# Two-layer trunk with window attention, gated recurrence, memory attention, squared-ReLU MLPs

A Trainium2 kernel in Tile, and a series of changes to it. Each change is traced through the code, then its result is given.

The kernel keeps 512 tokens transposed in `xall` in SBUF and runs an attention layer and a gated-recurrence layer, each with memory attention and an MLP, then a final norm. Weight tiles stream in on `nc.sync`; the scalar and vector engines split each into a high and a low float32r part, and `mm3` sums three matmuls per product in PSUM. The MLP uses a seven-product block scheme: `Quad` forms sums from its four weight blocks, `activations` forms the matching sums of activations, and `seven` adds the products in PSUM banks. Left and right pools open and close as stacks, so attention, recurrence and MLP buffers share the same bytes. Tracked tile accesses produce the semaphores, and each tag's `bufs` limits how many of its tiles are live at once.

## The inputs

The reference program's inputs, by name, type and shape:

~~~text
x: float32 [1, 512, 1024]
mem: float32 [1, 256, 1024]
positions: int32 [1, 512]
mix_norm: float32 [2, 1024]
mlp_norm: float32 [2, 1024]
mem_norm: float32 [1024]
final_norm: float32 [1024]
w_mem_kv: float32 [2, 1024, 1024]
w_out: float32 [2, 1536, 1024]
w_up: float32 [2, 1024, 4096]
w_down: float32 [2, 4096, 1024]
attn_w_in: float32 [1, 1024, 2048]
attn_sinks: float32 [1, 16]
lru_w_in: float32 [1, 1024, 2560]
lru_conv_w: float32 [1, 4, 1024]
lru_conv_b: float32 [1, 1024]
lru_wa: float32 [1, 2, 8, 128, 128]
lru_ba: float32 [1, 2, 1024]
lru_wx: float32 [1, 2, 8, 128, 128]
lru_bx: float32 [1, 2, 1024]
lru_lambda: float32 [1, 2, 1024]
~~~

## The kernel

This version passes the check below.

~~~python
from contextlib import ExitStack
import numpy as np
import concourse.bass as bass
import concourse.tile as tile
from concourse import mybir
from concourse._compat import with_exitstack
F32 = mybir.dt.float32
F32R = mybir.dt.float32r
I32 = mybir.dt.int32
AF = mybir.ActivationFunctionType
ALU = mybir.AluOpType
AX = mybir.AxisListType.X
PSUM = bass.MemoryType.PSUM
EPS = 1e-6
NEG = -1e30
S = 512
M = 256
D = 1024
KD = D // 128
NT = S // 128
MAGIC = 12582912.0
TWO_PI = 2.0 * np.pi
PI_BELOW = 3.141592
N_WTS = 208
C_MIX, C_MLP, C_MEM, C_FIN = 0, 16, 32, 40
C_CW, C_CB, C_BA, C_BX, C_LAM = 48, 80, 88, 104, 120
C_FREQ, C_SIGN, C_HPI, C_END = 136, 137, 138, 139
AHEAD_W = 250
AHEAD_E = 300
AHEAD_R = 60
AHEAD_T = 60
RAWS = 9
FIN_AT = 5
PRODUCTS = (1, 6, 7, 5, 3, 2, 4)
def two_pi_parts():
    parts, rest = [], TWO_PI
    for _ in range(3):
        e = np.floor(np.log2(rest)) - 6
        p = np.floor(rest / 2.0 ** e) * 2.0 ** e
        parts.append(float(p))
        rest -= p
    parts.append(float(np.float32(rest)))
    return parts
@with_exitstack
def trunk(ctx: ExitStack, tc, xT_d, memT_d, wts_d, cols_d, ident_d, mask_d, pos_d, sink_d, outT_d, out_d, order):
    nc = tc.nc
    V, A, T = nc.vector, nc.scalar, nc.tensor
    const = ctx.enter_context(tc.tile_pool(name="const", bufs=1))
    wp = ctx.enter_context(tc.tile_pool(name="wp", bufs=4))
    P = nc.gpsimd
    st = ctx.enter_context(tc.tile_pool(name="st", bufs=2))
    pad = ctx.enter_context(tc.tile_pool(name="pad", bufs=1, side="right"))
    pad.tile([128, 8], F32, name="pad")
    ps_m = ctx.enter_context(tc.tile_pool(name="ps_m", bufs=3, space=PSUM))
    ps_a = ctx.enter_context(tc.tile_pool(name="ps_a", bufs=2, space=PSUM))
    cols = const.tile([128, C_END], F32, name="cols")
    ident = const.tile([128, 128], F32, name="ident")
    ones = const.tile([128, 128], F32, name="ones")
    mask = const.tile([128, 384], F32, name="mask")
    sink = const.tile([128, 16], F32, name="sink")
    nsink = const.tile([128, 16], F32, name="nsink")
    m_bc = const.tile([128, M], F32, name="m_bc")
    m_col = const.tile([128, 2], F32, name="m_col")
    xall = const.tile([128, KD, S], F32, name="xT")
    xT = [xall[:, c] for c in range(KD)]
    def ahead(n):
        return tc.high_priority(offset=n)
    def col(i):
        return cols[:, i:i + 1]
    fetched = []
    def load_w(*key):
        if fetched:
            return split_w(*fetched.pop(0), key)
        return split_w(*fetch_w(), key)
    def fetch_w(pool=None):
        raw = (pool or wp).tile([128, 1024], F32, tag="raw", name="raw", bufs=RAWS if pool else 2)
        nc.sync.dma_start(out=raw, in_=wts_d[fetch_n[0]])
        fetch_n[0] += 1
        return (raw,)
    fetch_n = [0]
    def split_w(raw, key):
        order.append(key)
        h = wp.tile([128, 1024], F32R, tag="wh", name="wh")
        l = wp.tile([128, 1024], F32R, tag="wl", name="wl")
        with ahead(AHEAD_W):
            A.copy(out=h, in_=raw)
            V.tensor_tensor(out=l, in0=raw, in1=h.bitcast(F32), op=ALU.subtract)
        return h, l
    def mm3(out, lhsT, rhs, start, stop):
        T.matmul(out, lhsT=lhsT[0], rhs=rhs[0], start=start, stop=False)
        T.matmul(out, lhsT=lhsT[0], rhs=rhs[1], start=False, stop=False)
        T.matmul(out, lhsT=lhsT[1], rhs=rhs[0], start=False, stop=stop)
    def part(pair, *idx):
        return (pair[(slice(None), 0) + idx], pair[(slice(None), 1) + idx])
    def wcol(w, i, n=128):
        return (w[0][:, i * n:(i + 1) * n], w[1][:, i * n:(i + 1) * n])
    def tok(t):
        return slice(t * 128, (t + 1) * 128)
    def mtile(n=S, name="mm"):
        return ps_m.tile([128, n], F32, tag="mm", name=name)
    def split(dst, src):
        A.copy(out=dst[0], in_=src)
        V.tensor_tensor(out=dst[1], in0=src, in1=dst[0].bitcast(F32), op=ALU.subtract)
    def split_scaled(dst, src, g):
        A.activation(out=dst[0], in_=src, func=AF.Copy, scale=g)
        V.scalar_tensor_tensor(out=dst[1], in0=src, scalar=g, in1=dst[0].bitcast(F32),
                               op0=ALU.mult, op1=ALU.subtract)
    def add_square(acc, src, first):
        if first:
            A.activation(out=acc, in_=src, func=AF.Square)
        else:
            sq = st.tile([128, S], F32, tag="sq", name="sq")[:, :src.shape[-1]]
            A.activation(out=sq, in_=src, func=AF.Square)
            V.tensor_tensor(out=acc, in0=acc, in1=sq, op=ALU.add)
    def rstd_of(acc, n, bc, pool=None):
        with ahead(AHEAD_R):
            r = rstd_cols([acc], n)
            nt = n // 128
            dg = (pool or st).tile([128, 4, 128], F32, tag="dg" if pool else "sq", name="dg")
            for t in range(nt):
                V.tensor_scalar(out=dg[:, t, :], in0=ident, scalar1=r[:, t:t + 1], scalar2=None, op0=ALU.mult)
            pb = ps_a.tile([128, S], F32, tag="pv", name="ps_bc", bufs=1)
            T.matmul(pb[:, :n], lhsT=ones, rhs=dg[:, :nt, :].rearrange("p t c -> p (t c)"), start=True, stop=True)
            A.copy(out=bc, in_=pb[:, :n])
        return r
    def rstd_cols(accs, n):
        nt = n // 128
        ps = ps_a.tile([128, S], F32, tag="pv", name="ps_ss", bufs=1)
        for t in range(nt):
            for i, acc in enumerate(accs):
                T.matmul(ps[:, t:t + 1], lhsT=acc[:, tok(t)], rhs=ones[:, 0:1], start=i == 0, stop=i == len(accs) - 1)
        v = st.tile([128, 4], F32, tag="v", name="v")[:, :nt]
        q = st.tile([128, 4], F32, tag="q", name="q")[:, :nt]
        r = st.tile([128, 4], F32, tag="r", name="r")[:, :nt]
        V.tensor_scalar(out=v, in0=ps[:, :nt], scalar1=1.0 / D, scalar2=EPS, op0=ALU.mult, op1=ALU.add)
        A.activation(out=q, in_=v, func=AF.Sqrt)
        V.reciprocal(out=r, in_=q)
        V.scalar_tensor_tensor(out=q, in0=r, scalar=-0.5, in1=r, op0=ALU.mult, op1=ALU.mult)
        V.tensor_tensor(out=q, in0=q, in1=v, op=ALU.mult)
        V.scalar_tensor_tensor(out=r, in0=q, scalar=1.5, in1=r, op0=ALU.add, op1=ALU.mult)
        return r
    def norm_in(pool, gcol):
        h = []
        acc = st.tile([128, S], F32, tag="acc", name="acc", bufs=1)
        for c in range(KD):
            t = pool.tile([128, 2, S], F32R, tag="h", name="h", bufs=KD)
            split_scaled(part(t), xT[c], col(gcol + c))
            add_square(acc, xT[c], c == 0)
            h.append(t)
        bc = st.tile([128, S], F32, tag="bc", name="bc", bufs=1)
        return h, rstd_of(acc, S, bc), bc
    def norm_full(pool, gcol):
        acc = st.tile([128, S], F32, tag="acc", name="acc", bufs=1)
        for c in range(KD):
            add_square(acc, xT[c], c == 0)
        bc = st.tile([128, S], F32, tag="bc", name="bc", bufs=1)
        rstd_of(acc, S, bc)
        h = []
        for c in range(KD):
            x = st.tile([128, S], F32, tag="sq", name="xn")
            V.scalar_tensor_tensor(out=x, in0=xT[c], scalar=col(gcol + c), in1=bc, op0=ALU.mult, op1=ALU.mult)
            t = pool.tile([128, 2, S], F32R, tag="h", name="h", bufs=KD)
            split(part(t), x)
            h.append(t)
        return h
    def proj(w, h, name):
        ps = mtile(S, name)
        for k in range(KD):
            mm3(ps, wcol(w, k), part(h[k]), k == 0, k == KD - 1)
        return ps
    def add_x(c, ps, cut=slice(0, S)):
        with ahead(AHEAD_E):
            V.tensor_tensor(out=xT[c][:, cut], in0=xT[c][:, cut], in1=ps, op=ALU.add)
    def w_out_group(l, row, o):
        for n2 in range(4):
            w = load_w("o", f"w_out{l}", row, n2 * 256)
            for n in range(2):
                ps = mtile(S, "ps_o")
                for k in range(4):
                    mm3(ps, wcol(w, n * 4 + k), part(o[k]), k == 0, k == 3)
                add_x(n2 * 2 + n, ps)
    def load_mem(pool, bufs=KD):
        raws, hs = [], []
        for c in range(KD):
            raw = pool.tile([128, M], F32, tag="mraw", name="mraw", bufs=bufs)
            nc.sync.dma_start(out=raw, in_=memT_d[c])
            raws.append(raw)
        for c in range(KD):
            t = pool.tile([128, 2, M], F32R, tag="memH", name="memH", bufs=KD)
            split_scaled(part(t), raws[c], col(C_MEM + c))
            hs.append(t)
        return raws, hs
    def mkv_tiles(pool):
        return ([pool.tile([128, 2, M], F32R, tag="mkh", name="mkh", bufs=4) for _ in range(4)],
                [pool.tile([128, 2, S], F32R, tag="mvh", name="mvh", bufs=2) for _ in range(2)])
    def mem_kv(l, pool, memH, mkh, mvh, stats=None, after_load=lambda: None):
        for i in range(4):
            w = load_w("s", f"w_mem{l}", i * 128)
            after_load()
            ps = ps_a.tile([128, M], F32, tag=("sc", "pt")[i % 2], name="ps_mk")
            for k in range(KD):
                mm3(ps, wcol(w, k), part(memH[k]), k == 0, k == KD - 1)
            if i == 0 and stats:
                stats()
            t = pool.tile([128, M], F32, tag="mkf", name="mkf", bufs=2)
            with ahead(AHEAD_E):
                V.tensor_tensor(out=t, in0=ps, in1=m_bc, op=ALU.mult)
            split(part(mkh[i]), t)
        for i in range(2):
            ps = [mtile(256, "ps_mv") for _ in range(2)]
            for half in range(2):
                w = load_w("m", f"w_mem{l}", half * 512, 512 + i * 256)
                after_load()
                for t in range(2):
                    for k in range(4):
                        mm3(ps[t], part(memH[half * 4 + k], tok(t)), wcol(w, k, 256), half == 0 and k == 0,
                            half == 1 and k == 3)
            for t in range(2):
                with ahead(AHEAD_E):
                    split_scaled(part(mvh[t], slice(i * 256, (i + 1) * 256)), ps[t], m_col[:, t:t + 1])
    def mem_attn(pool, w_in, col0, mkh, mvh, h, bc, o, bufs=2):
        for hd in range(4):
            ps = proj(load_w("s", w_in, col0 + hd * 128), h, "ps_mq")
            q = pool.tile([128, 2, S], F32R, tag="mq", name="mq", bufs=2)
            if bc is None:
                split_scaled(part(q), ps, 128.0 ** -0.5)
            else:
                qf = pool.tile([128, S], F32, tag="mqf", name="mqf", bufs=2)
                V.scalar_tensor_tensor(out=qf, in0=ps, scalar=128.0 ** -0.5, in1=bc, op0=ALU.mult, op1=ALU.mult)
                split(part(q), qf)
            p = pool.tile([128, NT, M], F32, tag="mp", name="mp", bufs=2)
            nm = pool.tile([128, NT], F32, tag="mnm", name="mnm", bufs=2)
            sm = pool.tile([128, NT], F32, tag="msm", name="msm", bufs=2)
            for g in range(2):
                sc = ps_a.tile([128, 2, M], F32, tag="sc", name="sc")
                for t2 in range(2):
                    mm3(sc[:, t2, :], part(q, tok(g * 2 + t2)), part(mkh[hd]), True, True)
                V.tensor_reduce(out=nm[:, g * 2:g * 2 + 2], in_=sc, axis=AX, op=ALU.max, negate=True)
                for t2 in range(2):
                    t = g * 2 + t2
                    A.activation(out=p[:, t, :], in_=sc[:, t2, :], func=AF.Exp, bias=nm[:, t:t + 1], scale=1.0,
                                 accum_out=sm[:, t:t + 1])
            V.reciprocal(out=sm, in_=sm)
            for t in range(NT):
                A.activation(out=p[:, t, :], in_=p[:, t, :], func=AF.Copy, scale=sm[:, t:t + 1])
            op = ps_a.tile([128, S], F32, tag="pv", name="pv", bufs=1)
            for m in range(2):
                pt = ps_a.tile([128, S], F32, tag="pt", name="pt")
                for t in range(NT):
                    T.transpose(pt[:, tok(t)], p[:, t, tok(m)], ident)
                ptr = pool.tile([128, 2, S], F32R, tag="mpt", name="mpt", bufs=2)
                split(part(ptr), pt)
                mm3(op, part(mvh[m], tok(hd)), part(ptr), m == 0, m == 1)
            split(part(o[hd]), op)
    class Quad:
        def __init__(self, pool, mat, k0, n0, first=False):
            self.a, self.pool, self.first = {}, pool, first
            self.key = ("q", mat, k0, n0)
        def raw(self, i, j):
            if (i, j) not in self.a:
                t = fetch_w(None if (j == 0 if self.first else (i, j) == (0, 1)) else self.pool)[0]
                order.append(self.key + (i, j))
                self.a[i, j] = t
            return self.a[i, j]
        def operand(self, i):
            a = self.raw
            with ahead(AHEAD_W):
                if i == 1:
                    a(0, 0), a(1, 0), a(1, 1)
                    op = split_raw(a(0, 0))
                    V.tensor_tensor(out=a(0, 0), in0=a(0, 0), in1=a(1, 0), op=ALU.add)
                    self.n = self.pool.tile([128, 1024], F32, tag="raw", name="wsum")
                    V.tensor_tensor(out=self.n, in0=a(0, 0), in1=a(1, 1), op=ALU.add)
                elif i == 6:
                    op = split_raw(self.n)
                    a(0, 1)
                elif i == 7:
                    op = split_raw(a(0, 0))
                    V.tensor_tensor(out=a(1, 0), in0=a(1, 0), in1=a(1, 1), op=ALU.add)
                elif i == 5:
                    op = split_raw(a(1, 0))
                    V.tensor_tensor(out=self.n, in0=self.n, in1=a(0, 1), op=ALU.add)
                else:
                    op = split_raw({3: self.n, 2: a(0, 1), 4: a(1, 1)}[i])
            return op
    def split_raw(raw):
        h = wp.tile([128, 1024], F32R, tag="wh", name="wh")
        l = wp.tile([128, 1024], F32R, tag="wl", name="wl")
        A.copy(out=h, in_=raw)
        V.tensor_tensor(out=l, in0=raw, in1=h.bitcast(F32), op=ALU.subtract)
        return h, l
    def blocks_of(pool):
        b = {0: pool.tile([128, 4, 256], F32, tag="b0", name="b0", bufs=1)}
        for j in (1, 2):
            b[j] = pool.tile([128, 2, 4, 256], F32, tag=f"b{j}", name=f"b{j}", bufs=1)
            b[j * 10 + 1], b[j * 10 + 2] = b[j][:, 0], b[j][:, 1]
        return b
    def activations(pool, tag, b, bufs):
        def factor(i, fine=False):
            t = pool.tile([128, 2, 4, 256], F32R, tag=tag, name=tag, bufs=bufs)
            src = b[{1: 11, 6: 0, 7: 12, 5: 11, 3: 22, 2: 21, 4: 0}[i]]
            with ahead(AHEAD_T):
                if i == 4:
                    V.tensor_tensor(out=b[0], in0=b[0], in1=b[21], op=ALU.subtract)
                for k in (((0, 2), (2, 4)) if i == 1 else ((0, 4),)):
                    k = slice(*k)
                    h, l, x = t[:, 0, k], t[:, 1, k], src[:, k]
                    if i == 6:
                        A.activation(out=h, in_=x, func=AF.Copy, scale=-1.0)
                        V.scalar_tensor_tensor(out=l, in0=x, scalar=-1.0, in1=h.bitcast(F32), op0=ALU.mult,
                                               op1=ALU.subtract)
                    else:
                        split((h, l), x)
                if i == 1:
                    V.tensor_tensor(out=b[11], in0=b[11], in1=b[12], op=ALU.subtract)
                    V.tensor_tensor(out=b[0], in0=b[22], in1=b[11], op=ALU.add)
                    V.tensor_tensor(out=b[12], in0=b[22], in1=b[12], op=ALU.subtract)
            return t
        return factor
    def seven(quads, factor, taken):
        x, y, z = {}, {}, {}
        for i in PRODUCTS:
            t = factor(i)
            for q, w in enumerate(quads):
                wh, wl = w.operand(i)
                if i in (1, 2, 7):
                    {1: x, 2: y, 7: z}[i][q] = seven_bank()
                bank = (x if i in (1, 6, 5, 3) else y if i == 2 else z)[q]
                for p in range(2):
                    out = bank[:, p * 256:(p + 1) * 256]
                    for k in range(4):
                        c = slice((p * 4 + k) * 128, (p * 4 + k + 1) * 128)
                        first, last = i in (1, 2, 7) and p == 0 and k == 0, p == 1 and k == 3
                        T.matmul(out, lhsT=wh[:, c], rhs=t[:, 0, k], start=first, stop=False,
                                 skip_group_check=True)
                        T.matmul(out, lhsT=wh[:, c], rhs=t[:, 1, k], start=False, stop=False,
                                 skip_group_check=True)
                        T.matmul(out, lhsT=wl[:, c], rhs=t[:, 0, k], start=False, stop=last,
                                 skip_group_check=True)
                with ahead(AHEAD_E):
                    taken(q, i, bank.rearrange("p (a t) -> p a t", a=2))
    n_bank = [0]
    def seven_bank():
        n_bank[0] += 1
        if n_bank[0] % 5 < 3:
            return mtile(S, "ps_7")
        return ps_a.tile([128, S], F32, tag=("sc", "pt")[n_bank[0] % 2], name="ps_7")
    HALVES = (slice(0, 256), slice(256, 512))
    def mlp(l, extra=None):
        hpm = tc.tile_pool(name=f"hm{l}", bufs=7, side="right")
        hm = hpm.__enter__()
        with tc.tile_pool(name=f"raws{l}", bufs=RAWS) as rp, tc.tile_pool(name=f"mlp{l}", bufs=2) as up:
            b = blocks_of(up)
            acc = st.tile([128, S], F32, tag="acc", name="acc", bufs=1)
            for c in range(KD):
                add_square(acc, xT[c], c == 0)
            bc = st.tile([128, S], F32, tag="bc", name="bc", bufs=1)
            rstd_of(acc, S, bc)
            for c in range(KD):
                two = [a.rearrange("p (t s) -> p t s", t=2) for a in (xT[c], bc)]
                V.scalar_tensor_tensor(out=b[c % 2 + 1][:, :, c // 2], in0=two[0], scalar=col(C_MLP + 8 * l + c),
                                       in1=two[1], op0=ALU.mult, op1=ALU.mult)
            make = activations(hm, "h7", b, 7)
            h = {}
            def h_of(i):
                if i not in h:
                    h[i] = make(i)
                return h[i]
            def emit_up(g):
                if g == 0:
                    for i in PRODUCTS:
                        h_of(i)
                b.update(blocks_of(up))
                def taken(q, i, bank):
                    k = slice(q * 2, q * 2 + 2)
                    if i in (1, 6):
                        A.copy(out=b[{1: 11, 6: 21}[i]][:, k], in_=bank)
                    elif i == 5:
                        A.copy(out=b[22][:, k], in_=bank)
                        finish(22, k, zs[q], True)
                    elif i == 7:
                        zs[q] = bank
                    else:
                        finish({3: 12, 2: 11, 4: 21}[i], k, bank, i != 3)
                def finish(n, k, bank, more):
                    u = b[n][:, k]
                    if more:
                        V.tensor_tensor(out=u, in0=bank, in1=u, op=ALU.add)
                        bank = u
                    A.activation(out=u, in_=bank, func=AF.Relu, scale=1.0 if n < 20 else -1.0)
                    A.activation(out=u, in_=u, func=AF.Square)
                zs = {}
                seven([Quad(rp, f"w_up{l}", 0, g * 8 + q * 4, g + q == 0) for q in range(2)], h_of, taken)
            def emit_down(g):
                def taken(q, i, bank):
                    if i == 7:
                        zs[q] = bank
                    for n in {1: (11,), 6: (21,), 7: (), 5: (22, 220), 3: (12,), 2: (11,), 4: (21,)}[i]:
                        src = bank
                        if n == 220:
                            n, src = 22, zs[q]
                        i0 = q * 4 + n // 10 - 1
                        dst = xall[:, i0:i0 + 3:2, HALVES[n % 10 - 1]]
                        V.tensor_tensor(out=dst, in0=dst, in1=src, op=ALU.add if n < 20 else ALU.subtract)
                zs = {}
                seven([Quad(rp, f"w_down{l}", g * 1024, q * 4) for q in range(2)],
                      activations(up, "u7", b, 2), taken)
            def emit_last():
                with tc.tile_pool(name="last", bufs=4, side="right") as lp:
                    u = {}
                    for n in (11, 21, 12, 22):
                        u[n] = lp.tile([128, 2, 4, 256], F32R, tag="ul", name="ul")
                        for k in range(2):
                            k = slice(2 * k, 2 * k + 2)
                            split((u[n][:, 0, k], u[n][:, 1, k]), b[n][:, k])
                    def down(w, half):
                        ps = mtile(256, "ps_d")
                        for k in range(KD):
                            mm3(ps, wcol(w, k), part(u[(11, 21)[k % 2] + half], k // 2), k == 0, k == KD - 1)
                        return ps
                    acc = st.tile([128, S], F32, tag="acc", name="acc", bufs=1)
                    for c in range(5):
                        w = load_w("s", f"w_down{l}", c * 128, 3 * 1024)
                        for half in range(2):
                            add_x(c, down(w, half), HALVES[half])
                        add_square(acc, xT[c], c == 0)
                    w = [load_w("s", f"w_down{l}", c * 128, 3 * 1024) for c in (5, 6, 7)]
                    for half in range(2):
                        cut = HALVES[half]
                        for c in (5, 6, 7):
                            add_x(c, down(w[c - 5], half), cut)
                            if half == 0 or c < 7:
                                add_square(acc[:, cut], xT[c][:, cut], False)
                        if half == 0:
                            final_first(acc, lp)
                    final_rest(acc, lp)
            for g in range(4):
                emit_up(g)
                if g == 3:
                    hpm.__exit__(None, None, None)
                    if extra:
                        extra()
                if g == 3 and l == 1:
                    emit_last()
                else:
                    emit_down(g)
    def final_first(acc, pool):
        cut = slice(0, 256)
        bc = pool.tile([128, 256], F32, tag="bcf", name="bcf")
        rstd_of(acc[:, cut], 256, bc, pool)
        for c in range(KD):
            V.scalar_tensor_tensor(out=xT[c][:, cut], in0=xT[c][:, cut], scalar=col(C_FIN + c), in1=bc,
                                   op0=ALU.mult, op1=ALU.mult)
            nc.sync.dma_start(out=outT_d[c], in_=xT[c][:, cut])
    def final_rest(acc, pool):
        cut = slice(256, S)
        sq = pool.tile([128, 256], F32, tag="bcf", name="sq7")
        A.activation(out=sq, in_=xT[7][:, cut], func=AF.Square)
        turned = [ps_a.tile([128, S], F32, tag=t, name="ps_out") for t in ("sc", "pt", "sc", "pt")]
        r = None
        for c in range(KD):
            A.activation(out=xT[c][:, cut], in_=xT[c][:, cut], func=AF.Copy, scale=col(C_FIN + c))
            if c == FIN_AT:
                r = rstd_cols([acc[:, cut], sq], 256)
            for t in range(2):
                T.transpose(turned[t * 2 + c // 4][:, tok(c % 4)], xT[c][:, tok(2 + t)], ident)
        for i in range(4):
            t, d = i // 2, i % 2
            o = pool.tile([128, S], F32, tag="fo", name="fo", bufs=4)
            if d == 0:
                A.activation(out=o, in_=turned[i], func=AF.Copy, scale=r[:, t:t + 1])
            else:
                V.tensor_scalar(out=o, in0=turned[i], scalar1=r[:, t:t + 1], scalar2=None, op0=ALU.mult)
            (nc.scalar if d == 0 else nc.sync).dma_start(out=out_d[tok(t), d * S:(d + 1) * S], in_=o)
    nc.gpsimd.memset(ones, 1.0)
    warm = const.tile([128, 1], F32, name="warm")
    A.activation(out=warm, in_=ones[:, 0:1], func=AF.Sqrt)
    nc.sync.dma_start(out=cols, in_=cols_d)
    nc.scalar.dma_start(out=ident, in_=ident_d)
    h_pool = tc.tile_pool(name="hp0", bufs=KD)
    hp = h_pool.__enter__()
    rope_pool = tc.tile_pool(name="ropet", bufs=2)
    rpt = rope_pool.__enter__()
    mkv_pool = tc.tile_pool(name="mkv0", bufs=1)
    kv0 = mkv_pool.__enter__()
    at_a = tc.tile_pool(name="at_a", bufs=1, side="right")
    ap = at_a.__enter__()
    mkh, mvh = mkv_tiles(kv0)
    with tc.tile_pool(name="memp", bufs=1) as mp:
        fetched.append(fetch_w())
        raws, memH = load_mem(mp)
        fetched.append(fetch_w())
        x_left = list(range(KD))
        def load_x():
            if x_left:
                c = x_left.pop(0)
                nc.sync.dma_start(out=xT[c], in_=xT_d[c])
        def mem_stats():
            macc = mp.tile([128, M], F32, tag="macc", name="macc")
            for c in range(KD):
                add_square(macc, raws[c], c == 0)
            V.tensor_copy(out=m_col, in_=rstd_of(macc, M, m_bc))
        mem_kv(0, mp, memH, mkh, mvh, mem_stats, load_x)
    h, rcol, bc = norm_in(hp, C_MIX)
    om = ap.tile([128, 4, 2, S], F32R, tag="om", name="om")
    o_mem = [om[:, j] for j in range(4)]
    ma_pool = tc.tile_pool(name="ma0", bufs=2)
    mem_attn(ma_pool.__enter__(), "attn_in", 1536, mkh, mvh, h, bc, o_mem)
    nc.scalar.dma_start(out=mask, in_=mask_d)
    nc.scalar.dma_start(out=sink, in_=sink_d.partition_broadcast(128))
    V.tensor_scalar(out=nsink, in0=sink, scalar1=-1.0, scalar2=None, op0=ALU.mult)
    ck = rpt.tile([128, S], F32, name="ck", bufs=1)
    sk = rpt.tile([128, S], F32, name="sk", bufs=1)
    with tc.tile_pool(name="rope", bufs=1) as rp:
        posi = rp.tile([128, S], I32, name="posi")
        nc.sync.dma_start(out=posi, in_=pos_d.partition_broadcast(128))
        ang = rp.tile([128, S], F32, name="ang")
        kk = rp.tile([128, S], F32, name="kk")
        V.tensor_copy(out=ang, in_=posi)
        V.tensor_scalar(out=ang, in0=ang, scalar1=col(C_FREQ), scalar2=None, op0=ALU.mult)
        for unit in (4096.0, 1.0):
            V.tensor_scalar(out=kk, in0=ang, scalar1=1.0 / (TWO_PI * unit), scalar2=MAGIC, op0=ALU.mult, op1=ALU.add)
            V.tensor_scalar(out=kk, in0=kk, scalar1=-MAGIC, scalar2=None, op0=ALU.add)
            for p in two_pi_parts():
                V.scalar_tensor_tensor(out=ang, in0=kk, scalar=-p * unit, in1=ang, op0=ALU.mult, op1=ALU.add)
        V.tensor_scalar(out=ang, in0=ang, scalar1=PI_BELOW, scalar2=-PI_BELOW, op0=ALU.min, op1=ALU.max)
        A.activation(out=sk, in_=ang, func=AF.Sin)
        A.activation(out=ck, in_=ang, func=AF.Abs)
        A.activation(out=ck, in_=ck, func=AF.Sin, scale=-1.0, bias=col(C_HPI))
    V.scalar_tensor_tensor(out=sk, in0=sk, scalar=col(C_SIGN), in1=bc, op0=ALU.mult, op1=ALU.mult)
    V.tensor_tensor(out=ck, in0=ck, in1=bc, op=ALU.mult)
    HALF = (slice(0, 64), slice(64, 128))
    swap = [i ^ 8 for i in range(32)]
    ka, vv, qq = {}, {}, {}
    for g in range(2):
        for ab in range(2):
            ka[g, ab] = ap.tile([128, 2, S], F32R, tag="k", name="k", bufs=4)
    for t in range(NT):
        vv[t] = ap.tile([128, 2, 2, 192], F32R, tag="v", name="v", bufs=NT)
        nc.gpsimd.memset(vv[t][:, :, :, 64:128].bitcast(F32), 0.0)
    def rope(ps):
        t = rpt.tile([128, S], F32, tag="rt", name="rt")
        sh = rpt.tile([128, S], F32, tag="rs", name="rs")
        with ahead(AHEAD_E):
            V.tensor_tensor(out=t, in0=ps, in1=ck, op=ALU.mult)
            V.stream_shuffle(out=sh, in_=ps, mask=swap)
        V.tensor_tensor(out=sh, in0=sh, in1=sk, op=ALU.mult)
        V.tensor_tensor(out=t, in0=t, in1=sh, op=ALU.add)
        return t
    for g in range(2):
        t = rope(proj(load_w("s", "attn_in", 1024 + g * 128), h, "ps_k"))
        for ab in range(2):
            k, s = ka[g, ab], HALF[ab]
            for to in HALF:
                A.copy(out=k[to, 0], in_=t[s])
            for to in HALF:
                V.tensor_tensor(out=k[to, 1], in0=t[s], in1=k[s, 0].bitcast(F32), op=ALU.subtract)
    wv = [load_w("m", "attn_in", half * 512, 1280) for half in range(2)]
    for t in range(NT):
        ps = mtile(256, "ps_v")
        for k in range(KD):
            mm3(ps, part(h[k], tok(t)), wcol(wv[k // 4], k % 4, 256), k == 0, k == KD - 1)
        src = ps.rearrange("p (g a e) -> p g a e", g=2, a=2)
        for g in range(2):
            dst = [vv[t][:, i, g, :].rearrange("p (a e) -> p a e", a=3)[:, 0:3:2, :] for i in range(2)]
            with ahead(AHEAD_E):
                split_scaled(dst, src[:, g], rcol[:, t:t + 1])
    ma_pool.__exit__(None, None, None)
    mkv_pool.__exit__(None, None, None)
    at_b = tc.tile_pool(name="at_b", bufs=1, side="right")
    qp = at_b.__enter__()
    for g in range(2):
        for j in range(4):
            t = rope(proj(load_w("s", "attn_in", (g * 4 + j) * 128), h, "ps_q"))
            qq[g, j] = qp.tile([128, 2, S], F32R, tag="q", name="q", bufs=8)
            for ab in range(2):
                s, q = HALF[ab], qq[g, j][:, ab]
                A.copy(out=q[s], in_=t[s])
                V.tensor_tensor(out=q[HALF[1 - ab]], in0=t[s], in1=q[s].bitcast(F32), op=ALU.subtract)
    rope_pool.__exit__(None, None, None)
    h_pool.__exit__(None, None, None)
    def win_attn(g, pool, o):
        for n in range(NT):
            k0, k1 = max(0, n - 1), min(NT, n + 2)
            nk = (k1 - k0) * 128
            m0 = (k0 - n + 1) * 128
            op = ps_a.tile([128, S], F32, tag="pv", name="pv", bufs=1)
            for ab in range(2):
                p = pool.tile([128, 4, 384], F32, tag="p", name="p", bufs=3)
                nm = pool.tile([128, 4], F32, tag="nm", name="nm", bufs=3)
                sm = pool.tile([128, 4], F32, tag="sm", name="sm", bufs=3)
                dn = pool.tile([128, 4], F32, tag="dn", name="dn", bufs=3)
                c0 = g * 8 + ab * 4
                for j in range(4):
                    sc = ps_a.tile([128, S], F32, tag="sc", name="sc")[:, :nk]
                    for i in range(2):
                        T.matmul(sc, lhsT=qq[g, j][:, ab, tok(n)], rhs=ka[g, ab][:, i, k0 * 128:k1 * 128],
                                 start=i == 0, stop=i == 1)
                    V.tensor_tensor_reduce(out=p[:, j, :nk], in0=sc, in1=mask[:, m0:m0 + nk],
                                           scale=-0.125, scalar=nsink[:, c0 + j:c0 + j + 1], op0=ALU.add, op1=ALU.min,
                                           accum_out=nm[:, j:j + 1])
                    A.activation(out=p[:, j, :nk], in_=p[:, j, :nk], func=AF.Exp, bias=nm[:, j:j + 1], scale=-1.0,
                                 accum_out=sm[:, j:j + 1])
                V.tensor_tensor(out=dn, in0=sink[:, c0:c0 + 4], in1=nm, op=ALU.add)
                A.activation(out=dn, in_=dn, func=AF.Exp)
                V.tensor_tensor(out=sm, in0=sm, in1=dn, op=ALU.add)
                V.reciprocal(out=sm, in_=sm)
                for j in range(4):
                    if ab:
                        A.activation(out=p[:, j, :nk], in_=p[:, j, :nk], func=AF.Copy, scale=sm[:, j:j + 1])
                    else:
                        V.tensor_scalar(out=p[:, j, :nk], in0=p[:, j, :nk], scalar1=sm[:, j:j + 1], scalar2=None,
                                        op0=ALU.mult)
                for kb in range(k0, k1):
                    pt = ps_a.tile([128, S], F32, tag="pt", name="pt")
                    for j in range(4):
                        T.transpose(pt[:, tok(j)], p[:, j, tok(kb - k0)], ident)
                    ptr = pool.tile([128, 2, S], F32R, tag="ptr", name="ptr", bufs=3)
                    split(part(ptr), pt)
                    mm3(op, part(vv[kb], g, slice(ab * 64, ab * 64 + 128)), part(ptr),
                        ab == 0 and kb == k0, ab == 1 and kb == k1 - 1)
            src = op.rearrange("p (j t) -> p j t", j=4)
            split((o[:, :, 0, tok(n)], o[:, :, 1, tok(n)]), src)
    at_c = tc.tile_pool(name="at_c", bufs=1, side="right")
    cp = at_c.__enter__()
    with tc.tile_pool(name="wa", bufs=2) as wa:
        o = [None, None]
        o[0] = cp.tile([128, 4, 2, S], F32R, name="o0")
        win_attn(0, wa, o[0])
        o[1] = cp.tile([128, 4, 2, S], F32R, name="o1")
        win_attn(1, wa, o[1])
        w_out_group(0, 1024, o_mem)
        for g in range(2):
            w_out_group(0, g * 512, [o[g][:, j] for j in range(4)])
    at_c.__exit__(None, None, None)
    at_b.__exit__(None, None, None)
    at_a.__exit__(None, None, None)
    mkv_pool = tc.tile_pool(name="mkv1", bufs=1, side="right")
    mem_pool = tc.tile_pool(name="memp1", bufs=1, side="right")
    mem1 = []
    def memory1():
        kv1 = mkv_pool.__enter__()
        mp = mem_pool.__enter__()
        mem1.extend([mkv_tiles(kv1), mp, load_mem(mp, 4)[1]])
    mlp(0, memory1)
    (mkh, mvh), mp, memH = mem1
    h_pool = tc.tile_pool(name="hp1", bufs=KD)
    hp = h_pool.__enter__()
    lo = tc.tile_pool(name="lo", bufs=KD)
    lop = lo.__enter__()
    h = norm_full(hp, C_MIX + 8)
    mem_kv(1, mp, memH, mkh, mvh)
    mem_pool.__exit__(None, None, None)
    o_mem = [lop.tile([128, 2, S], F32R, tag="o", name="om") for _ in range(4)]
    with tc.tile_pool(name="mem1", bufs=1) as m1:
        mem_attn(m1, "lru_in", 2048, mkh, mvh, h, None, o_mem)
    mkv_pool.__exit__(None, None, None)
    lr = tc.tile_pool(name="lr", bufs=2)
    lp = lr.__enter__()
    lam = cols[:, C_LAM:C_LAM + 16]
    sp4, sp8, ta, tb, te = [lp.tile([128, 16], F32, name=n, bufs=1) for n in ("sp4", "sp8", "ta", "tb", "te")]
    V.tensor_scalar(out=ta, in0=lam, scalar1=-1.0, scalar2=None, op0=ALU.mult)
    V.tensor_tensor(out=tb, in0=lam, in1=ta, op=ALU.min)
    A.activation(out=te, in_=tb, func=AF.Exp)
    V.tensor_scalar(out=tb, in0=te, scalar1=2.0, scalar2=None, op0=ALU.add)
    V.reciprocal(out=tb, in_=tb)
    V.tensor_tensor(out=te, in0=te, in1=tb, op=ALU.mult)
    V.tensor_tensor(out=tb, in0=te, in1=te, op=ALU.mult)
    V.memset(sp4, 1.0 / 19)
    for i in range(8, -1, -1):
        V.tensor_tensor(out=sp4, in0=sp4, in1=tb, op=ALU.mult)
        V.tensor_scalar(out=sp4, in0=sp4, scalar1=1.0 / (2 * i + 1), scalar2=None, op0=ALU.add)
    V.tensor_tensor(out=sp4, in0=sp4, in1=te, op=ALU.mult)
    V.tensor_scalar(out=sp4, in0=sp4, scalar1=2.0, scalar2=None, op0=ALU.mult)
    V.tensor_scalar(out=ta, in0=ta, scalar1=0.0, scalar2=None, op0=ALU.max)
    V.tensor_tensor(out=ta, in0=ta, in1=sp4, op=ALU.add)
    V.tensor_scalar(out=sp4, in0=ta, scalar1=4.0, scalar2=None, op0=ALU.mult)
    V.tensor_scalar(out=sp8, in0=ta, scalar1=-8.0, scalar2=None, op0=ALU.mult)
    rt, it, tt, xcs, xhs, hs, o_l = {}, {}, {}, {}, {}, {}, {}
    def xb_pair(c2):
        for c in (c2, c2 + 1):
            ps = proj(load_w("s", "lru_in", c * 128), h, "ps_xb")
            xc = xcs[c] = lp.tile([128, S], F32, tag="xc", name="xc", bufs=4)
            with ahead(AHEAD_E):
                A.activation(out=xc, in_=ps, func=AF.Identity, scale=col(C_CW + 8 + c), bias=col(C_CB + c))
                for tap in (0, 2, 3):
                    src = slice(max(0, tap - 1), S + min(0, tap - 1))
                    dst = slice(max(0, 1 - tap), S + min(0, 1 - tap))
                    V.scalar_tensor_tensor(out=xc[:, dst], in0=ps[:, src], scalar=col(C_CW + tap * 8 + c),
                                           in1=xc[:, dst], op0=ALU.mult, op1=ALU.add)
            xhs[c] = lp.tile([128, 2, S], F32R, tag="xh", name="xh", bufs=4)
            split(part(xhs[c]), xc)
    def lru_pair(c2):
        cs = (c2, c2 + 1)
        wg = load_w("g", c2)
        for e, c in enumerate(cs):
            rt[c] = lp.tile([128, 2, S], F32, tag="rt", name="rt", bufs=3)
            it[c] = lp.tile([128, 2, S], F32, tag="it", name="it", bufs=3)
            tt[c] = lp.tile([128, 2, S], F32, tag="tt", name="tt", bufs=3)
            for d in range(2):
                for b, (dst, bias) in enumerate(((rt[c], C_BA), (it[c], C_BX))):
                    pg = ps_a.tile([128, S], F32, tag=("sc", "pt")[b], name="ps_g")
                    mm3(pg, wcol(wg, e * 4 + d * 2 + b), part(xhs[c]), True, True)
                    A.activation(out=dst[:, d, :], in_=pg, func=AF.Sigmoid, scale=1.0, bias=col(bias + d * 8 + c))
        for c in cs:
            for d in range(2):
                A.activation(out=tt[c][:, d, :], in_=rt[c][:, d, :], func=AF.Tanh,
                             scale=sp4[:, d * 8 + c:d * 8 + c + 1])
        for c in cs:
            for d in range(2):
                A.activation(out=rt[c][:, d, :], in_=rt[c][:, d, :], func=AF.Exp,
                             scale=sp8[:, d * 8 + c:d * 8 + c + 1])
        for c in cs:
            A.activation(out=tt[c], in_=tt[c], func=AF.Sqrt)
        for c in cs:
            xc2 = xcs[c].rearrange("p (o t) -> p o t", o=1).to_broadcast([128, 2, S])
            V.tensor_tensor(out=it[c], in0=it[c], in1=xc2, op=ALU.mult)
            V.scalar_tensor_tensor(out=rt[c], in0=rt[c], scalar=1.0, in1=tt[c], op0=ALU.add, op1=ALU.mult)
            V.tensor_tensor(out=tt[c], in0=rt[c], in1=tt[c], op=ALU.mult)
            A.activation(out=tt[c], in_=tt[c], func=AF.Copy, scale=-1.0, bias=1.0)
            V.tensor_tensor(out=it[c], in0=it[c], in1=rt[c], op=ALU.mult)
            V.tensor_tensor_scan(out=rt[c][:, 0, :], data0=tt[c][:, 0, :], data1=it[c][:, 0, :], initial=0.0,
                                 op0=ALU.mult, op1=ALU.add)
            V.tensor_tensor_scan(out=rt[c][:, 1, ::-1], data0=tt[c][:, 1, ::-1], data1=it[c][:, 1, ::-1], initial=0.0,
                                 op0=ALU.mult, op1=ALU.add)
            hs[c] = lp.tile([128, S], F32, tag="hs", name="hs", bufs=4)
            V.tensor_tensor(out=hs[c], in0=rt[c][:, 0, :], in1=rt[c][:, 1, :], op=ALU.add)
    def gate_pair(c2):
        for c in (c2, c2 + 1):
            ps = proj(load_w("s", "lru_in", 1024 + c * 128), h, "ps_gt")
            gl = lp.tile([128, S], F32, tag="gl", name="gl")
            A.activation(out=gl, in_=ps, func=AF.Gelu_apprx_tanh)
            V.tensor_tensor(out=gl, in0=gl, in1=hs[c], op=ALU.mult)
            o_l[c] = lop.tile([128, 2, S], F32R, tag="o", name="ol")
            split(part(o_l[c]), gl)
    for step in ("x0", "x1", "r0", "g0", "x2", "r1", "g1", "x3", "r2", "mem", "r3", "g2", "g3"):
        if step == "mem":
            w_out_group(1, 1024, o_mem)
        else:
            {"x": xb_pair, "r": lru_pair, "g": gate_pair}[step[0]](2 * int(step[1]))
    for g in range(2):
        w_out_group(1, g * 512, [o_l[g * 4 + c] for c in range(4)])
    lr.__exit__(None, None, None)
    lo.__exit__(None, None, None)
    h_pool.__exit__(None, None, None)
    mlp(1)
def pack_weights(order, mats, lru_wa, lru_wx):
    out = np.empty((len(order), 128, 1024), np.float32)
    for i, key in enumerate(order):
        if key[0] == "g":
            g = [[m[0][d][c] for d in range(2) for m in (lru_wa, lru_wx)] for c in (key[1], key[1] + 1)]
            out[i] = np.stack([np.stack(e) for e in g]).transpose(2, 0, 1, 3).reshape(128, 1024)
            continue
        w = mats[key[1]]
        if key[0] == "q":
            r0, n0, i0, j0 = key[2:]
            b = w[r0:r0 + 1024, n0 * 128:n0 * 128 + 512].reshape(4, 2, 128, 2, 2, 128)
            b = b[:, j0, :, :, i0].transpose(1, 2, 0, 3)
        elif key[0] == "s":
            r0 = key[3] if len(key) > 3 else 0
            b = w[r0:r0 + 1024, key[2]:key[2] + 128].reshape(8, 128, 128).transpose(1, 0, 2)
        elif key[0] == "m":
            b = w[key[2]:key[2] + 512, key[3]:key[3] + 256].reshape(4, 128, 256).transpose(1, 0, 2)
        else:
            b = w[key[2]:key[2] + 512, key[3]:key[3] + 256].reshape(4, 128, 2, 128).transpose(1, 2, 0, 3)
        out[i] = b.reshape(128, 1024)
    return out
def pack_cols(mix_norm, mlp_norm, mem_norm, final_norm, conv_w, conv_b, ba, bx, lam):
    freq, sign, half_pi = np.zeros((3, 128), np.float32)
    inv = (500000.0 ** (-2.0 * np.arange(8) / 16)).astype(np.float32)
    half_pi[:] = np.pi / 2
    for p in range(128):
        if p % 64 < 16:
            freq[p] = inv[p % 8]
            sign[p] = -1.0 if p % 64 < 8 else 1.0
    rows = [a.reshape(-1, 128) for a in (mix_norm, mlp_norm, mem_norm, final_norm, conv_w, conv_b, ba, bx, lam)]
    return np.ascontiguousarray(np.concatenate(rows + [freq[None], sign[None], half_pi[None]], 0).T)
def kernel(x, mem, positions, mix_norm, mlp_norm, mem_norm, final_norm, w_mem_kv, w_out, w_up, w_down, attn_w_in,
           attn_sinks, lru_w_in, lru_conv_w, lru_conv_b, lru_wa, lru_ba, lru_wx, lru_bx, lru_lambda):
    import concourse.bacc as bacc
    from concourse.bass_utils import run_bass_kernel_spmd
    (x, mem, positions, mix_norm, mlp_norm, mem_norm, final_norm, w_mem_kv, w_out, w_up, w_down, attn_w_in, attn_sinks,
     lru_w_in, lru_conv_w, lru_conv_b, lru_wa, lru_ba, lru_wx, lru_bx, lru_lambda) = [np.asarray(a) for a in (
         x, mem, positions, mix_norm, mlp_norm, mem_norm, final_norm, w_mem_kv, w_out, w_up, w_down, attn_w_in,
         attn_sinks, lru_w_in, lru_conv_w, lru_conv_b, lru_wa, lru_ba, lru_wx, lru_bx, lru_lambda)]
    heads = [8 * g + 4 * ab + j for g in range(2) for j in range(4) for ab in range(2)]
    w_q = attn_w_in[0][:, :D].reshape(D, 16, 64)[:, heads].reshape(D, D)
    w_o = w_out[0][:D].reshape(16, 64, D)[heads].reshape(D, D)
    mats = {"attn_in": np.concatenate([w_q, attn_w_in[0][:, D:]], 1), "lru_in": lru_w_in[0],
            "w_out0": np.concatenate([w_o, w_out[0][D:]], 0), "w_out1": w_out[1]}
    for l in range(2):
        mats[f"w_mem{l}"], mats[f"w_up{l}"], mats[f"w_down{l}"] = w_mem_kv[l], w_up[l], w_down[l]
    j = np.arange(384)[None, :]
    i = np.arange(128)[:, None]
    arrays = {
        "xT": np.ascontiguousarray(x[0].T.reshape(8, 128, 512)),
        "memT": np.ascontiguousarray(mem[0].T.reshape(8, 128, 256)),
        "wts": np.empty((N_WTS, 128, 1024), np.float32),
        "cols": pack_cols(mix_norm, mlp_norm, mem_norm, final_norm, lru_conv_w, lru_conv_b, lru_ba, lru_bx, lru_lambda),
        "ident": np.eye(128, dtype=np.float32),
        "mask": np.where((j >= i) & (j <= i + 256), 0.0, NEG).astype(np.float32),
        "pos": np.ascontiguousarray(positions.reshape(512)),
        "sink": np.ascontiguousarray(attn_sinks.reshape(16)),
    }
    nc = bacc.Bacc("TRN2", target_bir_lowering=False, num_devices=1)
    args = [nc.dram_tensor(n, a.shape, mybir.dt.from_np(a.dtype), kind="ExternalInput").ap() for n, a in arrays.items()]
    outs = [nc.dram_tensor(n, sh, F32, kind="ExternalOutput").ap()
            for n, sh in (("outT", (8, 128, 256)), ("out", (256, 1024)))]
    order = []
    with tile.TileContext(nc) as tc:
        trunk(tc, *args, *outs, order)
    assert len(order) == N_WTS
    arrays["wts"] = pack_weights(order, mats, lru_wa, lru_wx)
    r = run_bass_kernel_spmd(nc, [arrays], core_ids=[0])
    first, rest = r.results[0]["outT"], r.results[0]["out"]
    return np.concatenate([first.reshape(1024, 256).T, rest], 0)[None]
~~~

## The check

Each version is built for the chip and then run in the instruction-level simulator with its race detector on. The run must end, and the outputs must be finite and agree with the reference within bounds. A version can fail by a data race (a PSUM bank conflict among them), a semaphore race, a deadlock, NaN or inf, wrong values, a read of memory that it has not written, or a refusal by the build. The simulator fills memory that was never written with NaN and refuses most reads of bytes that still belong to an earlier tile. Tile gives a tile its slot at its first write; tiles of one tag take their slots in the order in which the code first writes them, while other ready work may be reordered; a deadlock over slots is found when the kernel is built.

## Change 1, to the kernel above

~~~diff
--- before.py
+++ after.py
@@ -46,11 +46,9 @@
     nc = tc.nc
     V, A, T = nc.vector, nc.scalar, nc.tensor
     const = ctx.enter_context(tc.tile_pool(name="const", bufs=1))
-    wp = ctx.enter_context(tc.tile_pool(name="wp", bufs=4))
+    wp = ctx.enter_context(tc.tile_pool(name="wp", bufs=3))
     P = nc.gpsimd
     st = ctx.enter_context(tc.tile_pool(name="st", bufs=2))
-    pad = ctx.enter_context(tc.tile_pool(name="pad", bufs=1, side="right"))
-    pad.tile([128, 8], F32, name="pad")
     ps_m = ctx.enter_context(tc.tile_pool(name="ps_m", bufs=3, space=PSUM))
     ps_a = ctx.enter_context(tc.tile_pool(name="ps_a", bufs=2, space=PSUM))
     cols = const.tile([128, C_END], F32, name="cols")
~~~

The change lowers the default `bufs` of pool `wp` from four to three, which sizes tags `wh` and `wl`, and removes the `pad` pool. Two things are to be checked: whether every right-side pool is placed correctly without `pad`, and whether three slots cover all `wh` and `wl` tiles live at once, including the three weights held in `emit_last`.

`pad` reserved one tile of 8 fp32 values, 32 bytes per partition, which no line writes or reads. The right-side pools that remain form a stack on their own: `at_a`, `at_b`, `at_c` close in reverse order, `hm0` closes before `mkv1` and `memp1` open, and `hm1` closes before `last` opens. Each moves by 32 bytes, which keeps element alignment, and `wp` gives back 8 KiB, so every pool has its place.

Tags `wh` and `wl` now have three slots each, while `raw` keeps its explicit two. `seven` uses one operand at a time, `mem_kv` one weight at a time, and `wv` holds two. The largest demand is `w = [load_w("s", f"w_down{l}", c * 128, 3 * 1024) for c in (5, 6, 7)]`: three tiles per tag, read in both halves. They take the slots of weights 2, 3 and 4, whose matmuls depend on none of the three. `final_first` and `final_rest` load no weight, so no fourth tile is asked for.

Verdict: it passes the check.

Result: the version passed the check.

## Change 2, to the kernel above

~~~diff
--- before.py
+++ after.py
@@ -21,7 +21,7 @@
 MAGIC = 12582912.0
 TWO_PI = 2.0 * np.pi
 PI_BELOW = 3.141592
-N_WTS = 208
+N_WTS = 298
 C_MIX, C_MLP, C_MEM, C_FIN = 0, 16, 32, 40
 C_CW, C_CB, C_BA, C_BX, C_LAM = 48, 80, 88, 104, 120
 C_FREQ, C_SIGN, C_HPI, C_END = 136, 137, 138, 139
@@ -49,8 +49,6 @@
     wp = ctx.enter_context(tc.tile_pool(name="wp", bufs=4))
     P = nc.gpsimd
     st = ctx.enter_context(tc.tile_pool(name="st", bufs=2))
-    pad = ctx.enter_context(tc.tile_pool(name="pad", bufs=1, side="right"))
-    pad.tile([128, 8], F32, name="pad")
     ps_m = ctx.enter_context(tc.tile_pool(name="ps_m", bufs=3, space=PSUM))
     ps_a = ctx.enter_context(tc.tile_pool(name="ps_a", bufs=2, space=PSUM))
     cols = const.tile([128, C_END], F32, name="cols")
@@ -256,32 +254,27 @@
         def __init__(self, pool, mat, k0, n0, first=False):
             self.a, self.pool, self.first = {}, pool, first
             self.key = ("q", mat, k0, n0)
-        def raw(self, i, j):
-            if (i, j) not in self.a:
-                t = fetch_w(None if (j == 0 if self.first else (i, j) == (0, 1)) else self.pool)[0]
-                order.append(self.key + (i, j))
-                self.a[i, j] = t
-            return self.a[i, j]
+        def load(self, *parts):
+            t = fetch_w(None if self.first or parts == ((0, 1),) else self.pool)[0]
+            order.append(self.key + parts[0])
+            if len(parts) > 1:
+                P.dma_start(out=t, in_=wts_d[fetch_n[0]], accum_op=ALU.add)
+                fetch_n[0] += 1
+                order.append(self.key + parts[1])
+            return t
         def operand(self, i):
-            a = self.raw
+            a = self.a
             with ahead(AHEAD_W):
                 if i == 1:
-                    a(0, 0), a(1, 0), a(1, 1)
-                    op = split_raw(a(0, 0))
-                    V.tensor_tensor(out=a(0, 0), in0=a(0, 0), in1=a(1, 0), op=ALU.add)
-                    self.n = self.pool.tile([128, 1024], F32, tag="raw", name="wsum")
-                    V.tensor_tensor(out=self.n, in0=a(0, 0), in1=a(1, 1), op=ALU.add)
+                    a[11], a["s3"] = self.load((0, 0)), self.load((0, 0), (1, 0))
+                    a[22] = self.load((1, 1))
+                    a["n"] = self.pool.tile([128, 1024], F32, tag="raw", name="wsum")
+                    V.tensor_tensor(out=a["n"], in0=a["s3"], in1=a[22], op=ALU.add)
                 elif i == 6:
-                    op = split_raw(self.n)
-                    a(0, 1)
-                elif i == 7:
-                    op = split_raw(a(0, 0))
-                    V.tensor_tensor(out=a(1, 0), in0=a(1, 0), in1=a(1, 1), op=ALU.add)
-                elif i == 5:
-                    op = split_raw(a(1, 0))
-                    V.tensor_tensor(out=self.n, in0=self.n, in1=a(0, 1), op=ALU.add)
-                else:
-                    op = split_raw({3: self.n, 2: a(0, 1), 4: a(1, 1)}[i])
+                    a["s1"], a[12] = self.load((1, 0), (1, 1)), self.load((0, 1))
+                op = split_raw(a[{1: 11, 6: "n", 7: "s3", 5: "s1", 3: "n", 2: 12, 4: 22}[i]])
+                if i == 6:
+                    V.tensor_tensor(out=a["n"], in0=a["n"], in1=a[12], op=ALU.add)
             return op
     def split_raw(raw):
         h = wp.tile([128, 1024], F32R, tag="wh", name="wh")
~~~

The change forms the weight sums `s3` and `s1` with accumulating DMAs from `P`, takes all of the first `Quad`'s loads from `wp`, and removes `pad`. Two things are to be checked: whether each accumulating DMA follows its plain load and matches `order`, and whether the two `wp` slots of tag `raw` free up in the order the loads need.

`fetch_w` loads `t` on `nc.sync`, and the accumulating `P.dma_start` names the same `t`, so it waits for that load's completion. The Trainium skill, page "DMA: Bandwidth & Descriptors", allows accumulation on the GpSimd queue, which `P` is. Keys follow `fetch_n[0]` one for one: three more in each of 30 Quads, 208 + 90 = 298.

In `wp`, tag `raw` has two slots, written in this order: the first Quad's `a[11]`, `s3`, `a[22]`, `s1`, `a[12]`, then the second Quad's `a[12]`. Product 1 frees `a[11]` for `a[22]`, product 7 frees `s3` for `s1`, product 5 frees `s1` for `a[12]`. Now `a[22]`, kept until product 4, and `a[12]`, kept until product 2, fill both slots.

The second Quad's `a[12]` waits. Its `n` needs that tile before product 3 can split it. In `seven`, that split's `wh` precedes the first Quad's product 2 `wh`, so the first `a[12]` is never split and never freed. Behind this circle, `raws0` fills: two tiles of the second Quad and seven of `emit_down` take nine slots, and the next `wsum` finds none.

Verdict: it deadlocks.

Result: the version deadlocked.

~~~text
DeadlockException: Deadlock detected!
Tile raw_3112 (needed by I-3113, InstDMACopy from kernel.py::75) is waiting for a slot of tag 'raw' (without tag= or offset=, a tile's tag is its name) of pool 'wp' (bufs=2); all of that tag's slots are held by raw_3001, raw_3077.
Tile wsum_3506 (needed by I-3507, InstTensorTensor from kernel.py::272) is waiting for a slot of tag 'raw' of pool 'raws0' (bufs=9); all of that tag's slots are held by raw_3040, raw_3460, raw_3462, raw_3465, raw_3499, raw_3501, raw_3504, wsum_3042, wsum_3467.
If the tiles on a line above must be live at the same time, raise bufs= for their tag or give some of them another tag.
  line 803, in kernel: with tile.TileContext(nc) as tc:
~~~

## Change 3, on top of change 1

~~~diff
--- before.py
+++ after.py
@@ -29,7 +29,7 @@
 AHEAD_E = 300
 AHEAD_R = 60
 AHEAD_T = 60
-RAWS = 9
+RAWS = 10
 FIN_AT = 5
 PRODUCTS = (1, 6, 7, 5, 3, 2, 4)
 def two_pi_parts():
@@ -46,7 +46,7 @@
     nc = tc.nc
     V, A, T = nc.vector, nc.scalar, nc.tensor
     const = ctx.enter_context(tc.tile_pool(name="const", bufs=1))
-    wp = ctx.enter_context(tc.tile_pool(name="wp", bufs=3))
+    wp = ctx.enter_context(tc.tile_pool(name="wp", bufs=4))
     P = nc.gpsimd
     st = ctx.enter_context(tc.tile_pool(name="st", bufs=2))
     ps_m = ctx.enter_context(tc.tile_pool(name="ps_m", bufs=3, space=PSUM))
~~~

The change raises `RAWS` from nine to ten, enlarging tag `raw` in the `raws` pools, and returns `wp` to four buffers. Two things are to be checked: whether the pools open together in `mlp` and in attention fit SBUF at these sizes, and whether `fetch_w` and `wsum` agree on the slot count of tag `raw` and release slots in a workable order.

In `mlp` the open pools per partition are `const` 20.25 KiB, `wp` 8 + 16 + 16 = 40, `st` 8.2, `raws` 10 × 4 = 40, the `mlp` pool 36 and `hm` 7 × 8 = 56: about 200.4. The Trainium skill, page "SBUF — State Buffer", gives about 208. After `hm` closes, `mkv1` with `memp1` (38) or `last` (52) takes less. Memory attention with `ma0` and `rope` open comes to about 206.6, and window attention, with `wa` at 30.3 and the three right pools at 108, to about 206.7. The recurrence, with `hp1` and `lo` at 64 and `lr` at 72.3, comes to about 204.8.

`fetch_w` passes `bufs=RAWS` for the pool, and `wsum` takes the pool default, also `RAWS`, so both say ten. An ordinary pair of Quads holds eight tiles there and its two `(0, 1)` blocks in `wp`. The first pair holds seven there; its first Quad keeps `(0, 0)` and `(1, 0)` in `wp`. Product 7 frees `(0, 0)`, and the second Quad's `(0, 1)` takes that slot before product 3 needs it. A pair never waits on a later pair, so slots drain in order.

Verdict: it passes the check.

Result: the version passed the check.

## Change 4, on top of change 1

~~~diff
--- before.py
+++ after.py
@@ -46,7 +46,7 @@
     nc = tc.nc
     V, A, T = nc.vector, nc.scalar, nc.tensor
     const = ctx.enter_context(tc.tile_pool(name="const", bufs=1))
-    wp = ctx.enter_context(tc.tile_pool(name="wp", bufs=3))
+    wp = ctx.enter_context(tc.tile_pool(name="wp", bufs=4))
     P = nc.gpsimd
     st = ctx.enter_context(tc.tile_pool(name="st", bufs=2))
     ps_m = ctx.enter_context(tc.tile_pool(name="ps_m", bufs=3, space=PSUM))
@@ -351,13 +351,11 @@
             b = blocks_of(up)
             acc = st.tile([128, S], F32, tag="acc", name="acc", bufs=1)
             for c in range(KD):
+                for t in range(2):
+                    A.activation(out=b[(11, 12, 21, 22)[c % 2 * 2 + t]][:, c // 2], in_=xT[c][:, HALVES[t]],
+                                 func=AF.Copy, scale=col(C_MLP + 8 * l + c))
                 add_square(acc, xT[c], c == 0)
             bc = st.tile([128, S], F32, tag="bc", name="bc", bufs=1)
-            rstd_of(acc, S, bc)
-            for c in range(KD):
-                two = [a.rearrange("p (t s) -> p t s", t=2) for a in (xT[c], bc)]
-                V.scalar_tensor_tensor(out=b[c % 2 + 1][:, :, c // 2], in0=two[0], scalar=col(C_MLP + 8 * l + c),
-                                       in1=two[1], op0=ALU.mult, op1=ALU.mult)
             make = activations(hm, "h7", b, 7)
             h = {}
             def h_of(i):
~~~

The change fills the `mlp` blocks `b` with gain-scaled copies of `xT`, removes the `rstd_of` call and the multiply by `bc`, and restores four `wp` buffers. Two things are to be checked: whether the per-token scale still reaches the values that `emit_down` and `emit_last` add to `xT`, and whether each copy lands in the block that `activations` expects.

`bc` is still allocated, but its only writer in `mlp`, `rstd_of(acc, S, bc)`, is gone, and so is its only reader. It never receives a slot, and no read of unwritten memory follows. `acc` is summed and then read by nothing. The blocks now hold `xT[c]` times `col(C_MLP + 8 * l + c)`, without the token's factor r. `seven` is linear, so each combined result is z instead of r·z. `finish` applies `Relu` and `Square` with no scale but a sign, giving relu(z)² where r²·relu(z)² is due. `emit_down` and `emit_last` add products of these values to `xT` with no further factor. The residual part of `xT` is not scaled along with them, so the later norms cannot cancel the difference.

The copies go to the right places: `c % 2 * 2 + t` selects 11 and 12 for even `c`, 21 and 22 for odd `c`, with row `c // 2` and token half `t`, which is the layout `activations` reads. Both MLPs therefore run to the end on inputs that were never normalised, and the output is wrong.

Verdict: it gives wrong values.

Result: the version gave wrong values.

~~~text
output 0 (1, 512, 1024): relative error 1.342e+00 (under 2e-2 is asked for); farthest at (0, 399, 279): 4.011868000030518 for -2.821526527404785
~~~
